# A change to a kernel

A Trainium2 kernel in Tile. Each change is traced through the code before it is run; then its result is given, and at the end why.

## The inputs

From the reference program:

~~~python
D_MODEL = 1024
BATCH = 1
SEQ = 512
DEPTH = 1
DEC_BATCH = 8
DEC_SEQ = 4
PAST_LEN = 4096
PAGE_SIZE = 128
LRU_WIDTH = D_MODEL // 2
LRU_HEADS = 8
LRU_HEAD_DIM = LRU_WIDTH // LRU_HEADS
LRU_CONV = 4
LRU_C = 8.0
SC_WIDTH = D_MODEL // 2
SC_CONV = 3
SSM_WIDTH = D_MODEL // 2
SSM_GROUP = 16
SSM_GROUPS = SSM_WIDTH // SSM_GROUP
SSM_STATE = 64
N_BRANCH = 3
D_FF = 4 * D_MODEL
N_IN = 2 * LRU_WIDTH + 3 * SC_WIDTH + SSM_WIDTH + N_BRANCH * D_MODEL
SPLITS = [LRU_WIDTH, 2 * LRU_WIDTH, 2 * LRU_WIDTH + SC_WIDTH, 2 * LRU_WIDTH + 2 * SC_WIDTH,
          2 * LRU_WIDTH + 3 * SC_WIDTH, 2 * LRU_WIDTH + 3 * SC_WIDTH + SSM_WIDTH]
ALPHA = (2 * DEPTH) ** 0.25
BETA = (8 * DEPTH) ** -0.25
LN_EPS = 1e-5
kernel_name = "hybrid_rglru_shortconv_s5_step"
F32 = jnp.float32
_first_inputs = setup_inputs
_narrow_inputs = setup_inputs
~~~

## The kernel

This version passes the check below. Parts that the changes do not touch are left out, as marked.

~~~python
import math
from contextlib import ExitStack
import numpy as np
import concourse.bass as bass
import concourse.tile as tile
from concourse import mybir
from concourse._compat import with_exitstack
from concourse.masks import make_identity
F32 = mybir.dt.float32
F32R = mybir.dt.float32r
I32 = mybir.dt.int32
AF = mybir.ActivationFunctionType
ALU = mybir.AluOpType
MUL, ADD, SUB = ALU.mult, ALU.add, ALU.subtract
D = 1024
NB, NS = 8, 4
TS = NB * NS
TP = 512
T = TS + TP
H2 = T // 2
HA = TS + TP // 2
HB = TP // 2
KT = D // 128
NCH = T // 4
ALPHA = 2.0 ** 0.25
EPS = 1e-5
MAGIC = 12582912.0
DFF = 4096
NG = DFF // 512
RAHEAD = 2
W2 = 1
AH1 = 4
CP = {}
# ... lines 34 to 39 left out
NCP = _o
ST = {"lc": 0, "lh": 108, "sc": 144, "sr": 216, "si": 360}
NST = 504
def z_blocks():
    us = [20, 21, 22, 23]
    xy = [b for c in range(4) for b in (c, 4 + c)]
    sb = [8, 9, 10, 11]
    cs = [b for c in range(4) for b in (12 + c, 16 + c)]
    return us, xy, sb, cs
@with_exitstack
def kernel_body(ctx: ExitStack, tc: tile.TileContext, I, O):
    nc = tc.nc
    V, S, G, PE = nc.vector, nc.scalar, nc.gpsimd, nc.tensor
    const = ctx.enter_context(tc.tile_pool(name="const", bufs=1))
    slot = ctx.enter_context(tc.tile_pool(name="slot", bufs=14))
    rawp = ctx.enter_context(tc.tile_pool(name="rawp", bufs=3))
    wp = ctx.enter_context(tc.tile_pool(name="wp", bufs=4))
    tp_ = ctx.enter_context(tc.tile_pool(name="tmp", bufs=4))
    small = ctx.enter_context(tc.tile_pool(name="small", bufs=6))
    psb = ctx.enter_context(tc.tile_pool(name="psb", bufs=4, space=bass.MemoryType.PSUM))
    ph1 = ExitStack()
    s1 = ph1.enter_context(tc.tile_pool(name="s1", bufs=1))
    s2 = ph1.enter_context(tc.tile_pool(name="s2", bufs=2))
    def stile(dt=F32, shape=(128, 4, T), name="s"):
        return slot.tile(list(shape), dt, tag="s", name=name)
    def ttile(n=T, name="t"):
        return tp_.tile([128, n], F32, tag="t", name=name)
    def big():
        return psb.tile([128, 2, 512], F32, tag="big", name="big")
    def flat(ps):
        return ps[:, :, 0:H2]
    def two(ap):
        return ap.rearrange("p (h n) -> p h n", h=2)
    NSUB = I["w"].shape[0]
    wst = {"raw": 0, "sub": 0, "r": {}, "hl": {}, "wp2": None, "cnt": -1, "ahead": 2, "lim": NSUB}
    def w_load(i):
        r = rawp.tile([128, 1024], F32, tag="raw", name="raw")
        nc.sync.dma_start(out=r, in_=I["w"][i])
        wst["r"][i] = r
    def w_raw(i):
        while wst["raw"] <= min(i + RAHEAD, NSUB - 1):
            w_load(wst["raw"])
            wst["raw"] += 1
    def w_split(i):
        w_raw(i)
        r = wst["r"].pop(i)
        h, l = wtile()
        S.copy(h, r)
        V.tensor_tensor(l, r, h.bitcast(F32), op=SUB)
        wst["hl"][i] = (h, l)
    def wtile():
        pool = wp
        if wst["wp2"] is not None:
            wst["cnt"] += 1
            if wst["cnt"] % (4 + W2) >= 4:
                pool = wst["wp2"]
        h = pool.tile([128, 1024], F32R, tag="wh", name="wh")
        l = pool.tile([128, 1024], F32R, tag="wl", name="wl")
        return h, l
    def wget(i, ahead=None):
        ahead = wst["ahead"] if ahead is None else ahead
        while wst["sub"] <= min(i + ahead, wst["lim"] - 1):
            w_split(wst["sub"])
            wst["sub"] += 1
        return wst["hl"].pop(i)
    cur = [0]
    def wnext(ahead=None):
        r = wget(cur[0], ahead)
        cur[0] += 1
        return r
    def mm3(pairs, first, last, wh, wl, xh, xl):
        for oi, (w, x) in enumerate(((wh, xh), (wh, xl), (wl, xh))):
            for out, a, b in pairs:
                PE.matmul(out, w, x[:, a:b], start=first and oi == 0, stop=last and oi == 2)
    HALVES = ((0, H2), (H2, T))
    PHALVES = ((0, HA), (HA, T))
    def outs_flat(ps):
        return [(ps[:, h, 0:H2], h * H2, (h + 1) * H2) for h in range(2)]
    def outs_p(ps):
        return [(ps[:, 0, 0:HA], 0, HA), (ps[:, 1, TS:HA], HA, T)]
    warm = const.tile([128, 1], F32, name="warm")
# ... lines 121 to 123 left out
    xh = [stile(F32R, name="xh") for _ in range(2)]
    xl = [stile(F32R, name="xl") for _ in range(2)]
    cp = const.tile([128, NCP], F32, name="cp")
    gw = const.tile([128, 2, 4, 128], F32, name="gw")
    def C(n, a=0, b=None):
        o, w = CP[n]
        return cp[:, o + a:o + (w if b is None else b)]
    st = const.tile([128, NST], F32, name="st")
# ... lines 132 to 136 left out
    UW = 384
    wu = {}
    for q in range(4):
        r = rawp.tile([128, 1024], F32, tag="raw", name="raw")
# ... lines 141 to 147 left out
        h = wp.tile([128, 1024], F32R, tag="wh", name="wh")
        l = wp.tile([128, 1024], F32R, tag="wl", name="wl")
# ... lines 150 to 161 left out
    ident = const.tile([128, 128], F32, name="ident")
    make_identity(nc, ident)
    def X(k):
        return xh[k // 4][:, k % 4], xl[k // 4][:, k % 4]
    U = stile(shape=(128, 16, NCH), name="U")
    us_t = stile(shape=(128, 4, 4, NCH), name="us_t")
    def us_evac(ct, ps):
        for h in range(2):
            src = ps[:, h, 0:H2].rearrange("p (n s) -> p s n", s=4)
            dst = us_t[:, ct, :, h * (NCH // 2):(h + 1) * (NCH // 2)]
            (S.copy if h else V.tensor_copy)(dst, src)
# ... lines 173 to 181 left out
    for ct in range(3):
        us_evac(ct, ups[ct])
    def tt(e, o, a, b, op):
        e.tensor_tensor(o, a, b, op=op)
    def ts(e, o, a, s0, s1_, op0, op1=None):
        if op1 is None:
            e.tensor_scalar(o, a, s0, None, op0=op0)
        else:
            e.tensor_scalar(o, a, s0, s1_, op0=op0, op1=op1)
    def ptile(n, name, dt=F32):
        return const.tile([128, n], dt, name=name)
    scr = {"o": 0}
    def stemp(n):
        o = scr["o"]
        scr["o"] += n
        return scr["t"][:, o:o + n]
    def precise_exp(dst, v, n, name):
        k = stemp(n)
        r = stemp(n)
# ... lines 201 to 213 left out
    P = {}
    def params():
# ... lines 216 to 235 left out
        V.scalar_tensor_tensor(sp, sp, 2.0, sq, op0=MUL, op1=ADD)
# ... lines 237 to 264 left out
        sn = const.tile([128, 8, 16], F32, name="sn")
        cn = const.tile([128, 8, 16], F32, name="cn")
# ... lines 267 to 295 left out
        A_r = const.tile([128, 16, 4], F32, name="A_r")
        A_i = const.tile([128, 16, 4], F32, name="A_i")
        F_r = const.tile([128, 16, 4], F32, name="F_r")
        F_i = const.tile([128, 16, 4], F32, name="F_i")
        u1, u2 = stemp(16), stemp(16)
        def cmul(orr, oi, ar, ai, br, bi):
            tt(V, u1, ar, br, MUL)
            tt(V, u2, ai, bi, MUL)
            tt(V, orr, u1, u2, SUB)
            tt(V, u1, ar, bi, MUL)
            tt(V, u2, ai, br, MUL)
            tt(V, oi, u1, u2, ADD)
# ... lines 308 to 354 left out
    Y = stile(shape=(128, 16, NCH), name="Y")
    zc = stile(shape=(128, 4, 4, NCH), name="zc")
    SU = {}
    ssr = const.tile([128, 16, NB], F32, name="ssr")
    ssi = const.tile([128, 16, NB], F32, name="ssi")
    def ssm_pre(u):
        j0 = 2 * u
        bc = s1.tile([128, 2, 4, 32], F32, tag="bc", name="bc", bufs=2)
        nc.sync.dma_start(out=bc, in_=I["bc"][:, j0:j0 + 2])
        wt = s1.tile([128, 2, 2, 4, 32], F32, tag="wt", name="wt")
        oo = s2.tile([128, 2, 2, 4, 32], F32, tag="oo", name="oo")
        t1 = s1.tile([128, 2, 4, 32], F32, tag="xc", name="sp1")
        t2 = s1.tile([128, 2, 4, 32], F32, tag="xd", name="sp2")
        nci = s2.tile([128, 2, 32], F32, tag="nci", name="nci")
        sh = [128, 2, 4, 32]
        def cb(x):
            return x[:, j0:j0 + 2].unsqueeze(3).to_broadcast(sh)
        def bb(i):
            return bc[:, :, i].unsqueeze(2).to_broadcast(sh)
# ... lines 374 to 389 left out
    def ssm_a(u):
# ... lines 391 to 398 left out
        W = s1.tile([128, 2, 2, 128], F32, tag="W", name="W")
# ... lines 400 to 404 left out
        M = s1.tile([128, 2, 128], F32, tag="M", name="M")
# ... lines 406 to 417 left out
    def ssm_b(u):
        q = SU[u]
        W = q["W"]
# ... lines 421 to 430 left out
        sr, si = sps[0][:, :, NB:], sps[1][:, :, NB:]
        er, ei = P["E_r"][:, j0:j0 + 2], P["E_i"][:, j0:j0 + 2]
        X_ = s1.tile([128, 2, 2, 128], F32, tag="X", name="X")
        a = s1.tile([128, 2, 128], F32, tag="xa", name="xa")
        b = s1.tile([128, 2, 128], F32, tag="xb", name="xb")
        c = s1.tile([128, 2, 128], F32, tag="xc", name="xc")
        d = s1.tile([128, 2, 128], F32, tag="xd", name="xd")
# ... lines 438 to 447 left out
        HP = s2.tile([128, 2, 2, 137], F32, tag="HP", name="HP")
# ... lines 449 to 460 left out
    def ssm_c(u):
        q = SU.pop(u)
        M, oo, HP = q["M"], q["oo"], q["HP"]
        b = big()
        y = b[:, 0, 0:2 * NCH].rearrange("p (j n) -> p j n", j=2)
        for j in range(2):
            PE.matmul(y[:, j], M[:, j], U[:, 2 * u + j], start=True, stop=False)
            PE.matmul(y[:, j], oo[:, 0, j].rearrange("p s c -> p (s c)"), HP[:, 0, j, 0:NCH], start=False, stop=False)
            PE.matmul(y[:, j], oo[:, 1, j].rearrange("p s c -> p (s c)"), HP[:, 1, j, 0:NCH], start=False, stop=True)
        S.activation(Y[:, 2 * u:2 * u + 2], y, AF.Gelu_apprx_tanh)
    def z_move(jj):
        for s in range(4):
            nc.sync.dma_start(out=zc[32 * jj:32 * jj + 32, :, s], in_=Y[32 * s:32 * s + 32, jj:16:4])
    def ssm_state():
        a4r = P["A_r"][:, :, 3].unsqueeze(2).to_broadcast([128, 16, NB])
        a4i = P["A_i"][:, :, 3].unsqueeze(2).to_broadcast([128, 16, NB])
        h0r = C("h0r").rearrange("p (j b) -> p j b", j=16)
        h0i = C("h0i").rearrange("p (j b) -> p j b", j=16)
        a = s1.tile([128, 16, NB], F32, tag="xa", name="fa")
        b = s1.tile([128, 16, NB], F32, tag="xb", name="fb")
        tt(G, a, a4r, h0r, MUL)
        tt(G, b, a4i, h0i, MUL)
        tt(G, a, a, b, SUB)
        tt(G, st_sr[:, :, 0:NB], a, ssr, ADD)
        tt(G, a, a4r, h0i, MUL)
        tt(G, b, a4i, h0r, MUL)
        tt(G, a, a, b, ADD)
        tt(G, st_si[:, :, 0:NB], a, ssi, ADD)
    def z_tile(outs):
        h, l = wnext()
        for k in range(KT):
            a, b = X(k)
            sl = slice(k * 128, k * 128 + 128)
            mm3(outs, k == 0, k == KT - 1, h[:, sl], l[:, sl], a, b)
    ps = big()
    z_tile(outs_flat(ps))
    us_evac(3, ps)
    params()
    def u_move(jj):
        for sx in range(4):
            nc.sync.dma_start(out=U[32 * sx:32 * sx + 32, jj:16:4], in_=us_t[32 * jj:32 * jj + 32, :, sx])
    SL, SH_, SSC = C("slc"), C("slh"), C("ssc")
    aT = stile(name="aT")
    bx = stile(name="bx")
    gy = stile(name="gy")
    xcs = {}
    def a_conv(ct, ps):
        xp = ttile(571, "xp")
        xs = xp[:, 0:56].rearrange("p (b k) -> p b k", b=NB)
        V.tensor_copy(xs[:, :, 0:3], SL[:, 24 * ct:24 * ct + 24].rearrange("p (b k) -> p b k", b=NB))
        V.memset(xp[:, 56:59], 0.0)
        S.copy(xs[:, :, 3:7], ps[:, 0, 0:TS].rearrange("p (b s) -> p b s", b=NB))
        S.copy(two(xp[:, 59:571]), ps[:, :, TS:HA])
        S.copy(st_lc[:, ct, 0:NB], xs[:, :, 4:7])
        S.copy(st_lc[:, ct, NB], xp[:, 568:571])
        def w(k):
            return C("caw", 4 * k + ct, 4 * k + ct + 1)
        acc = ttile(568, "cacc")
        V.tensor_scalar(acc, xp[:, 0:568], w(0), C("cab", ct, ct + 1), op0=MUL, op1=ADD)
        for k in (1, 2):
            V.scalar_tensor_tensor(acc, xp[:, k:568 + k], w(k), acc, op0=MUL, op1=ADD)
        xc = ttile(T, "xc")
        V.scalar_tensor_tensor(xc[:, 0:TS].rearrange("p (b s) -> p b s", b=NB), xs[:, :, 3:7], w(3),
                               acc[:, 0:56].rearrange("p (b k) -> p b k", b=NB)[:, :, 0:4], op0=MUL, op1=ADD)
        V.scalar_tensor_tensor(xc[:, TS:T], xp[:, 59:571], w(3), acc[:, 56:568], op0=MUL, op1=ADD)
        xcs[ct] = xc
# ... lines 527 to 541 left out
    AQ = {}
    def a_sqrt():
        AQ["q"] = stile(name="q")
        S.activation(AQ["q"], aT, AF.Sqrt, scale=-1.0)
    def a_coef(ct):
        r = ttile(T, "r")
        ts(G, r, aT[:, ct], -1.0, 1.0, MUL, ADD)
        V.reciprocal(r, r)
        ts(G, aT[:, ct], r, 2.0, -1.0, MUL, ADD)
        tt(V, r, r, AQ["q"][:, ct], MUL)
        tt(V, bx[:, ct], bx[:, ct], r, MUL)
    def a_scan():
        tm = s1.tile([128, 4, NB], F32, tag="tm", name="tm")
        prev = C("slh").rearrange("p (c b) -> p c b", c=4)
        for s in range(4):
            tt(V, tm, aT[:, :, s:TS:4], prev, MUL)
            prev = bx[:, :, s:TS:4]
            tt(V, prev, tm, prev, ADD)
        S.copy(st_lh[:, :, 0:NB], prev)
        for ct in range(4):
            V.tensor_tensor_scan(bx[:, ct, TS:T], aT[:, ct, TS:T], bx[:, ct, TS:T], 0.0, op0=MUL, op1=ADD)
        S.copy(st_lh[:, :, NB:NB + 1], bx[:, :, T - 1:T])
        AQ["ah"], AQ["al"] = stile(F32R, name="ah"), stile(F32R, name="al")
    def a_out(ct):
        ah, al = AQ["ah"], AQ["al"]
        tt(V, gy[:, ct], gy[:, ct], bx[:, ct], MUL)
        S.copy(ah[:, ct], gy[:, ct])
        tt(V, al[:, ct], gy[:, ct], ah[:, ct].bitcast(F32), SUB)
    side = {}
    def at(i, f, *a):
        side.setdefault(i, []).append((f, a))
    def run_side(i):
        for f, a in side.pop(i, []):
            f(*a)
    U0 = 13
    for u in range(8):
        at(U0 + 2 * u - 3, ssm_pre, u)
        at(U0 + 2 * u, ssm_a, u)
        at(U0 + 2 * u + 1, ssm_b, u)
        at(U0 + 2 * u + 3, ssm_c, u)
    for jj in range(4):
        at(1 + jj, u_move, jj)
        at(U0 + 18 + jj, z_move, jj)
    for ct in range(4):
# ... lines 586 to 589 left out
    side[9].insert(0, (a_sqrt, ()))
    at(13, a_scan)
    at(U0 + 18, ssm_state)
    ti = 0
    for ct in range(4):
        ps = big()
# ... lines 596 to 599 left out
        ps = big()
# ... lines 601 to 605 left out
    for ct in range(4):
        ps = big()
# ... lines 608 to 611 left out
    bh, bl = stile(F32R, name="bh"), stile(F32R, name="bl")
    for ct in range(4):
        ps = big()
# ... lines 615 to 620 left out
        ps = big()
# ... lines 622 to 631 left out
        def w(k):
            return C("cbw", 4 * k + ct, 4 * k + ct + 1)
# ... lines 634 to 643 left out
        run_side(ti)
        ti += 1
    m = [stile(name="m") for _ in range(2)]
    def k4(ps_outs, W, c, kh, kl):
        h, l = W
        for k in range(4):
            sl = slice(k * 256 + c * 128, k * 256 + c * 128 + 128)
            mm3(ps_outs, k == 0, k == 3, h[:, sl], l[:, sl], kh[:, k], kl[:, k])
    def merge(kh, kl, first, out=None):
        nonlocal ti
        W = None
        for mt in range(8):
            g = big()
            z_tile(outs_flat(g))
            if mt % 2 == 0:
                W = wnext()
            p = big()
            k4(outs_flat(p), W, mt % 2, kh, kl)
            th = ttile(T, "th")
            S.activation(two(th), flat(g), AF.Tanh, scale=0.5)
            dst = m[mt // 4][:, mt % 4]
            if first:
                V.scalar_tensor_tensor(two(dst), two(th), 1.0, flat(p), op0=ADD, op1=MUL)
            else:
                V.scalar_tensor_tensor(two(th), two(th), 1.0, flat(p), op0=ADD, op1=MUL)
                tt(G if out is None else V, dst, dst, th, ADD)
            if out is not None:
                hd, ld = (t[mt // 4][:, mt % 4] for t in out)
                S.mul(hd, dst, 0.5)
                V.scalar_tensor_tensor(ld, dst, 0.5, hd.bitcast(F32), op0=MUL, op1=SUB)
            run_side(ti)
            ti += 1
    merge(bh, bl, True)
    merge(AQ["ah"], AQ["al"], False)
    for i in sorted(side):
        run_side(i)
    ph1.close()
    srp = ctx.enter_context(tc.tile_pool(name="srp", bufs=1))
    upp = ctx.enter_context(tc.tile_pool(name="upp", bufs=1))
    wst["wp2"] = ctx.enter_context(tc.tile_pool(name="wp2", bufs=W2))
    wst["ahead"] = 2 + W2
    zf = zc.rearrange("p c s n -> p c (s n)")
    zh, zl = stile(F32R, name="zh"), stile(F32R, name="zl")
    for ct in range(4):
        S.copy(zh[:, ct], zf[:, ct])
        tt(V, zl[:, ct], zf[:, ct], zh[:, ct].bitcast(F32), SUB)
    ch, cl = stile(F32R, name="ch"), stile(F32R, name="cl")
    W = None
    for ct in range(4):
        if ct % 2 == 0:
            W = wnext()
        ps = big()
        k4(outs_flat(ps), W, ct % 2, zh, zl)
        th = ttile(T, "th")
        S.activation(two(th), flat(ps), AF.Tanh, bias=P["hb"][:, 8 + ct:9 + ct], scale=0.5)
        V.scalar_tensor_tensor(th, th, 1.0, zf[:, ct], op0=ADD, op1=MUL)
        tv = th.rearrange("p (s n) -> p n s", s=4)
        cv, dv = (t[:, ct].rearrange("p (n s) -> p n s", s=4) for t in (ch, cl))
        S.mul(cv, tv, 0.5)
        V.scalar_tensor_tensor(dv, tv, 0.5, cv.bitcast(F32), op0=MUL, op1=SUB)
    mh = [stile(F32R, name="mh") for _ in range(2)]
    ml = [stile(F32R, name="ml") for _ in range(2)]
    merge(ch, cl, False, (mh, ml))
    nc.sync.dma_start(out=O["st"], in_=st)
    x1 = [stile(name="x1") for _ in range(2)]
    for a in range(2):
# ... lines 710 to 713 left out
    x1l = [stile(F32R, name="x1l") for _ in range(2)]
    def pair_ap(t, mp, a, b):
        return t[mp // 2][:, 2 * (mp % 2):2 * (mp % 2) + 2, a:b]
    TOK = ((0, 32), (32, 160), (160, 288), (288, 416), (416, 544))
    L = {}
    epst = const.tile([128, 1], F32, name="epst")
    V.memset(epst, EPS)
    l1g = const.tile([128, 8], F32, name="l1g")
    ts(V, l1g, C("l1g"), -0.5, None, MUL)
    def ln_T(t):
        c0, c1 = TOK[t]
        n = c1 - c0
        tp = big()
        for ft in range(8):
            o = 128 * (ft % 4)
            PE.transpose(tp[0:n, ft // 4, o:o + 128], x1[ft // 4][:, ft % 4, c0:c1], ident)
        bs = small.tile([128, 2, 6], F32, tag="bs", name="bs")
        for h in range(2):
            V.bn_stats(bs[0:n, h], tp[0:n, h])
        L[t] = [n, tp, bs]
    def ln_rstd(n, bs):
        mv = small.tile([128, 2], F32, tag="mv", name="mv")
        V.bn_aggr(mv[0:n], bs[0:n])
        rs = small.tile([128, 4], F32, tag="rs", name="rs")
        v, y, q, nm = (rs[0:n, i:i + 1] for i in range(4))
        mu = mv[0:n, 0:1]
        S.activation(y, mv[0:n, 1:2], AF.Sqrt, bias=epst[0:n])
        ts(V, v, mv[0:n, 1:2], EPS, None, ADD)
        V.reciprocal(y, y)
        V.scalar_tensor_tensor(q, y, v, y, op0=MUL, op1=MUL)
        V.scalar_tensor_tensor(y, q, 3.0, y, op0=SUB, op1=MUL)
        return mu, y, nm
    def ln1_N(t):
        n, tp, bs = L[t]
        mu, y, nm = ln_rstd(n, bs)
        V.scalar_tensor_tensor(nm, mu, -1.0, y, op0=MUL, op1=MUL)
        xn = stile(shape=(128, 2, 512), name="xn")
        S.activation(xn[0:n], tp[0:n], AF.Identity, bias=nm, scale=y)
        L[t] = [n, xn]
# ... lines 753 to 769 left out
    def kmm(outs, W, nk, kw, c, xs, k0, K):
        h, l = W
        for k in range(nk):
            sl = slice(k * kw + c, k * kw + c + 128)
            kk = k0 + k
            mm3(outs, kk == 0, kk == K - 1, h[:, sl], l[:, sl], xs[0][kk // 4][:, kk % 4], xs[1][kk // 4][:, kk % 4])
    def tokmm(out, W, xs, k0, K, c0, first):
        h, l = W
        for k in range(2):
            kk = k0 + k
            xa, xb = (x[kk // 4][:, kk % 4, c0:c0 + 128] for x in xs)
            sl = slice(512 * k, 512 * k + 512)
            for oi, (x, w) in enumerate(((xa, h), (xa, l), (xb, h))):
                PE.matmul(out, x, w[:, sl], start=first and kk == 0 and oi == 0, stop=kk == K - 1 and oi == 2)
    def wo_A():
        for mp in range(4):
            ps = big()
            for e in range(2):
                kmm([(ps[:, e, 0:HA], 0, HA)], wnext(), KT, 128, 0, (mh, ml), 0, KT)
            r = pair_ap(x1, mp, 0, HA)
            V.scalar_tensor_tensor(r, r, ALPHA, ps[:, :, 0:HA], op0=MUL, op1=ADD)
    bsB = [small.tile([128, 2, 6], F32, tag="bs", name="bs") for _ in range(2)]
    wob = {}
    def wo_B(i):
# ... lines 794 to 796 left out
        W = wnext()
# ... lines 798 to 816 left out
    def up_tile(g, f, lo, hi):
        if g not in fs:
            fs[g] = ([stile(F32R, name="fh")], [stile(F32R, name="fl")])
        fh, fl = fs[g][0][0], fs[g][1][0]
        ps = big()
        t = ttile(T, "rl")
        tv = t[:, 0:hi - lo]
        if hi - lo == T:
            kmm(outs_flat(ps), wnext(), KT, 128, 0, (x1h, x1l), 0, KT)
            S.activation(two(tv), flat(ps), AF.Relu)
        else:
            kmm([(ps[:, 0, 0:hi - lo], lo, hi)], wnext(), KT, 128, 0, (x1h, x1l), 0, KT)
            S.activation(tv, ps[:, 0, 0:hi - lo], AF.Relu)
        tt(V, tv, tv, tv, MUL)
        S.copy(fh[:, f, lo:hi], tv)
        tt(V, fl[:, f, lo:hi], tv, fh[:, f, lo:hi].bitcast(F32), SUB)
# ... lines 833 to 838 left out
    for i in range(8):
        up_tile(i // 4, i % 4, HA, T)
    X1 = [[t[i] for t in (x1h, x1l)] for i in range(2)]
    N1, N2 = slice(0, H2), slice(H2, T)
    Tt = [stile(F32R, shape=(128, 2, 4, H2), name="Tt") for _ in range(4)]
    def t_make():
        sr = srp.tile([128, 2, 4, H2], F32, tag="sr", name="sr")
        u, v = sr[:, 0], sr[:, 1]
        def put(i, t):
            S.copy(Tt[i][:, 0], t)
            V.tensor_tensor(Tt[i][:, 1], t, Tt[i][:, 0].bitcast(F32), op=SUB)
        tt(V, u, x1[0][:, :, N2], x1[0][:, :, N1], SUB)
        put(0, u)
        tt(V, v, x1[1][:, :, N2], u, SUB)
        put(1, v)
        tt(V, u, x1[1][:, :, N2], x1[0][:, :, N2], SUB)
        put(2, u)
        tt(V, v, x1[1][:, :, N1], v, SUB)
        put(3, v)
    def B(i, n):
        return [x[:, :, n] for x in X1[i]]
    def Tx(i):
        return [Tt[i][:, 0], Tt[i][:, 1]]
    wq = {"prep": [], "n": 0, "live": 0, "t": []}
    def pump():
        while wq["live"] < 4 + W2 and wq["n"] < len(wq["prep"]):
            wq["t"].append(wq["prep"][wq["n"]]())
            wq["n"] += 1
            wq["live"] += 1
    def take():
        pump()
        return wq["t"].pop(0)
    def done():
        wq["live"] -= 1
        pump()
    def raw(i, j):
        w_raw(j)
        return wst["r"][i]
    def split(src, n=1024):
        h, l = wtile()
        S.copy(h[:, 0:n], src)
        V.tensor_tensor(l[:, 0:n], src, h[:, 0:n].bitcast(F32), op=SUB)
        return h, l
    def add_plain(i):
        wq["prep"].append(lambda: split(raw(i, i)))
    def add_pair(i):
        sd = {}
        def p_s():
            a, b = raw(i, i), raw(i + 1, i)
            sr = srp.tile([128, 2048], F32, tag="sr", name="sr")
            A11, A12, A21, A22 = a[:, 0:512], a[:, 512:], b[:, 0:512], b[:, 512:]
            S1, S2, S3, S4 = (sr[:, 512 * q:512 * q + 512] for q in range(4))
            tt(G, S1, A21, A22, ADD)
            tt(G, S2, S1, A11, SUB)
            tt(G, S3, A11, A21, SUB)
            tt(G, S4, A12, S2, SUB)
            sd["s"] = sr
            return split(sr[:, 0:1024])
        wq["prep"] += [lambda: split(raw(i, i)), p_s, lambda: split(sd["s"][:, 1024:]),
                       lambda: split(raw(i + 1, i)[:, 512:], 512)]
    def prod(out, W, o, x):
        h, l = W
        for k in range(4):
            sl = slice(o + 128 * k, o + 128 * k + 128)
            for oi, (w, y) in enumerate(((h, x[0]), (h, x[1]), (l, x[0]))):
                PE.matmul(out, w[:, sl], y[:, k], start=k == 0 and oi == 0, stop=k == 3 and oi == 2)
    def up_pair(g, q):
        if g not in fs:
            fs[g] = ([stile(F32R, name="fh")], [stile(F32R, name="fl")])
        fh, fl = fs[g][0][0], fs[g][1][0]
        t = [ttile(T, "rl") for _ in range(2)]
        uu = upp.tile([128, 4, H2], F32, tag="uu", name="uu")
        p1, u2, u3, u4 = (uu[:, i] for i in range(4))
        def mk():
            return big()[:, 0, 0:H2]
        P1 = mk()
        Wa = take()
        prod(P1, Wa, 0, B(0, N1))
        S.copy(p1, P1)
        Ws = take()
        P5 = mk()
        prod(P5, Ws, 0, Tx(0))
        P6 = mk()
        prod(P6, Ws, 512, Tx(1))
        done()
        tt(V, u2, P6, p1, ADD)
        tt(V, u4, P5, u2, ADD)
        Wt = take()
        P7 = mk()
        prod(P7, Wt, 0, Tx(2))
        tt(V, u3, P7, u2, ADD)
        tt(V, t[1][:, N2], P7, u4, ADD)
        P4 = mk()
        Wz = take()
        prod(P4, Wz, 0, Tx(3))
        done()
        tt(V, t[1][:, N1], P4, u3, ADD)
        P2 = mk()
        prod(P2, Wa, 512, B(1, N1))
        done()
        tt(V, t[0][:, N1], P2, p1, ADD)
        P3 = mk()
        prod(P3, Wt, 512, B(1, N2))
        done()
        tt(V, t[0][:, N2], P3, u4, ADD)
        for e in range(2):
            f, v = 2 * q + e, t[e]
            S.activation(v, v, AF.Relu)
            S.activation(v, v, AF.Square)
            S.copy(fh[:, f], v)
            tt(V, fl[:, f], v, fh[:, f].bitcast(F32), SUB)
    def down_mp(g, mp, W):
        for e in range(2):
            ps = big()
            kmm(outs_flat(ps), W, 4, 256, 128 * e, fs[g], 0, 4)
            dst = two(x1[mp // 2][:, 2 * (mp % 2) + e])
            V.scalar_tensor_tensor(dst, dst, ALPHA if g == 0 else 1.0, flat(ps), op0=MUL, op1=ADD)
    t_make()
    base = cur[0]
# ... lines 958 to 963 left out
    for g in range(2, NG):
        for q in range(2):
            for mp in (2 * q, 2 * q + 1):
                down_mp(g - 2, mp, take())
                done()
            up_pair(g, q)
        fs.pop(g - 2)
    cur[0] = base
    def downh(Ws, g, a, b, ln=()):
        n = b - a
        for mp in range(4):
            ps = big()
            for e in range(2):
                kmm([(ps[:, e, 0:n], a, b)], Ws[mp], 4, 256, 128 * e, fs[g], 0, 4)
            r = pair_ap(x1, mp, a, b)
            V.tensor_tensor(r, r, ps[:, :, 0:n], op=ADD)
            if mp < len(ln):
                ln_T(ln[mp])
                ln2_N(ln[mp])
# ... lines 983 to 1002 left out
    def wslot():
        i = cur[0]
        cur[0] += 1
        assert wst["sub"] == i
        w_raw(i)
        wst["sub"] += 1
        r = wst["r"].pop(i)
        t = stile(F32R, shape=(128, 2, 1024), name="w7")
        S.copy(t[:, 0], r)
        V.tensor_tensor(t[:, 1], r, t[:, 0].bitcast(F32), op=SUB)
        return t[:, 0], t[:, 1]
    def toklast(out, c, c0):
        for e in range(2):
            h, l = W7[2 * c + e]
            for k in range(4):
                xa, xb = (x[0][:, k, c0:c0 + 128] for x in fs[g7])
                sl = slice(256 * k, 256 * k + 256)
                for oi, (x, w) in enumerate(((xa, h), (xa, l), (xb, h))):
                    PE.matmul(out[:, 256 * e:256 * e + 256], x, w[:, sl], start=False, stop=e == 1 and k == 3 and oi == 2)
# ... lines 1022 to 1032 left out
    for t in (3, 4):
        c0, c1 = TOK[t]
        ps = [big() for _ in range(2)]
        bs = small.tile([128, 2, 6], F32, tag="bs", name="bs")
# ... lines 1037 to 1043 left out
def _layout(i):
    f = np.float32
    def A(n):
        return np.asarray(i[n], dtype=f)
    x = np.concatenate([A("x_sample").reshape(TS, D), A("x_prompt").reshape(TP, D)], axis=0)
    xT = x.T.reshape(KT, 128, T).transpose(1, 0, 2)
    w_in = A("w_in")[0]
    def k8(w, cols):
        return w[:, cols].reshape(8, 128, -1).transpose(1, 0, 2).reshape(128, -1)
    def blk(w, b):
        return k8(w, slice(128 * b, 128 * b + 128))
    def k4(w, c):
        return w[:, 256 * c:256 * c + 256].reshape(4, 128, 256).transpose(1, 0, 2).reshape(128, 1024)
    us, xy, sb, cs = z_blocks()
    subs = []
    u3 = w_in[:, 128 * us[0]:128 * us[0] + 384].reshape(4, 2, 128, 384).transpose(0, 2, 1, 3).reshape(4, 128, 768)
    for q in range(4):
        subs.append(np.concatenate([u3[q], np.zeros((128, 256), f)], axis=1))
# ... lines 1062 to 1064 left out
    pj = {"a": A("proj_a")[0], "b": A("proj_b")[0], "c": A("proj_c")[0]}
    def merge(base, p):
        for mt in range(8):
            subs.append(blk(w_in, base + mt))
            if mt % 2 == 0:
                subs.append(k4(p, mt // 2))
    merge(32, pj["b"])
    merge(24, pj["a"])
# ... lines 1073 to 1075 left out
    merge(40, pj["c"])
# ... lines 1077 to 1084 left out
    def ups(g):
        for b in range(4):
            subs.append(blk(mu, 4 * g + b))
    def downs(g):
        for c in range(4):
            subs.append(k4(md[512 * g:512 * g + 512], c))
    for _ in range(2):
# ... lines 1092 to 1102 left out
    def fm(v):
        return v.reshape(-1, 128).T
    def gp(v):
        return v.reshape(16, 128).T
    cols = {
# ... lines 1108 to 1116 left out
        "d": np.tile(A("ssm_d")[0].reshape(16, 32).T, (4, 1)),
# ... lines 1118 to 1139 left out
def _unlayout(y, st):
    lc = st[:, 0:108].reshape(128, 4, 9, 3).transpose(2, 3, 1, 0).reshape(9, 3, 512)
    lh = st[:, 108:144].reshape(128, 4, 9).transpose(2, 1, 0).reshape(9, 512)
    sc = st[:, 144:216].reshape(128, 4, 9, 2).transpose(2, 3, 1, 0).reshape(9, 2, 512)
    sr = st[:, 216:360].reshape(128, 16, 9).transpose(2, 1, 0).reshape(9, 32, 64)
    si = st[:, 360:504].reshape(128, 16, 9).transpose(2, 1, 0).reshape(9, 32, 64)
    ys, yp = y[:TS].reshape(NB, NS, D), y[TS:].reshape(1, TP, D)
    states = (lc, lh, sc, sr, si)
    return (yp, ys) + tuple(np.ascontiguousarray(s[8:9][None]) for s in states) + \
        tuple(np.ascontiguousarray(s[0:8][None]) for s in states)
def kernel(**inputs):
# ... lines 1151 to 1155 left out
    I = {k: nc.dram_tensor(f"in_{k}_dram", v.shape, F32, kind="ExternalInput").ap() for k, v in lay.items()}
    O = {
        "y": nc.dram_tensor("out_0_dram", (T, D), F32, kind="ExternalOutput").ap(),
        "st": nc.dram_tensor("out_1_dram", (128, NST), F32, kind="ExternalOutput").ap(),
# ... lines 1160 to 1165 left out
~~~

## The check

Each version is built for the chip and then run in the instruction-level simulator with its race detector on. The run must end, and the outputs must be finite and agree with the reference within bounds. A version can fail by a data race, a semaphore race, a deadlock, NaN or inf, wrong values, a read of memory that it has not written, or a refusal by the build. The simulator fills memory that was never written with NaN and refuses most reads of bytes that still belong to an earlier tile. Tile gives a tile its slot at its first write; tiles of one tag take their slots in the order in which the code first writes them, while other ready work may be reordered; a deadlock over slots is found when the kernel is built.

## Change 1, to the kernel above

~~~diff
--- before.py
+++ after.py
@@ -30,6 +30,11 @@
 RAHEAD = 2
 W2 = 1
 AH1 = 4
+UA = [13, 15, 17, 19, 21, 22, 24, 25]
+UB = [a + 1 for a in UA]
+UC = [a + (2 if a > 18 else 3) for a in UA]
+UP = [max(a - 3, UB[i - 2] if i > 1 else 0) for i, a in enumerate(UA)]
+K4_FIRST = {"a": (3,), "c": ()}
 CP = {}
 _o = 0
 for _n, _w in (("caw", 16), ("cab", 4), ("gxb", 4), ("gab", 4), ("lam", 4), ("cbw", 12), ("glb", 4),
@@ -71,7 +76,7 @@
     def two(ap):
         return ap.rearrange("p (h n) -> p h n", h=2)
     NSUB = I["w"].shape[0]
-    wst = {"raw": 0, "sub": 0, "r": {}, "hl": {}, "wp2": None, "cnt": -1, "ahead": 2, "lim": NSUB}
+    wst = {"raw": 0, "sub": 0, "r": {}, "hl": {}, "wp2": None, "cnt": -1, "ahead": 2, "lim": 38}
     def w_load(i):
         r = rawp.tile([128, 1024], F32, tag="raw", name="raw")
         nc.sync.dma_start(out=r, in_=I["w"][i])
@@ -80,19 +85,20 @@
         while wst["raw"] <= min(i + RAHEAD, NSUB - 1):
             w_load(wst["raw"])
             wst["raw"] += 1
-    def w_split(i):
+    def w_split(i, pool=None):
         w_raw(i)
         r = wst["r"].pop(i)
-        h, l = wtile()
+        h, l = wtile(pool)
         S.copy(h, r)
         V.tensor_tensor(l, r, h.bitcast(F32), op=SUB)
         wst["hl"][i] = (h, l)
-    def wtile():
-        pool = wp
-        if wst["wp2"] is not None:
-            wst["cnt"] += 1
-            if wst["cnt"] % (4 + W2) >= 4:
-                pool = wst["wp2"]
+    def wtile(pool=None):
+        if pool is None:
+            pool = wp
+            if wst["wp2"] is not None:
+                wst["cnt"] += 1
+                if wst["cnt"] % (4 + W2) >= 4:
+                    pool = wst["wp2"]
         h = pool.tile([128, 1024], F32R, tag="wh", name="wh")
         l = pool.tile([128, 1024], F32R, tag="wl", name="wl")
         return h, l
@@ -352,8 +358,7 @@
             tt(G, b, ei, cb, MUL)
             tt(G, E_i[:, :, n:2 * n], a, b, ADD)
         P.update(E_r=E_r, E_i=E_i)
-    Y = stile(shape=(128, 16, NCH), name="Y")
-    zc = stile(shape=(128, 4, 4, NCH), name="zc")
+    ZC, YT = [], []
     SU = {}
     ssr = const.tile([128, 16, NB], F32, name="ssr")
     ssi = const.tile([128, 16, NB], F32, name="ssi")
@@ -467,10 +472,16 @@
             PE.matmul(y[:, j], M[:, j], U[:, 2 * u + j], start=True, stop=False)
             PE.matmul(y[:, j], oo[:, 0, j].rearrange("p s c -> p (s c)"), HP[:, 0, j, 0:NCH], start=False, stop=False)
             PE.matmul(y[:, j], oo[:, 1, j].rearrange("p s c -> p (s c)"), HP[:, 1, j, 0:NCH], start=False, stop=True)
+        if not YT:
+            YT.append(stile(shape=(128, 16, NCH), name="Y"))
+        Y = YT[0]
         S.activation(Y[:, 2 * u:2 * u + 2], y, AF.Gelu_apprx_tanh)
     def z_move(jj):
+        if not ZC:
+            ZC.append(stile(shape=(128, 4, 4, NCH), name="zc"))
+        zc = ZC[0]
         for s in range(4):
-            nc.sync.dma_start(out=zc[32 * jj:32 * jj + 32, :, s], in_=Y[32 * s:32 * s + 32, jj:16:4])
+            nc.sync.dma_start(out=zc[32 * jj:32 * jj + 32, :, s], in_=YT[0][32 * s:32 * s + 32, jj:16:4])
     def ssm_state():
         a4r = P["A_r"][:, :, 3].unsqueeze(2).to_broadcast([128, 16, NB])
         a4i = P["A_i"][:, :, 3].unsqueeze(2).to_broadcast([128, 16, NB])
@@ -561,27 +572,26 @@
         for ct in range(4):
             V.tensor_tensor_scan(bx[:, ct, TS:T], aT[:, ct, TS:T], bx[:, ct, TS:T], 0.0, op0=MUL, op1=ADD)
         S.copy(st_lh[:, :, NB:NB + 1], bx[:, :, T - 1:T])
-        AQ["ah"], AQ["al"] = stile(F32R, name="ah"), stile(F32R, name="al")
     def a_out(ct):
-        ah, al = AQ["ah"], AQ["al"]
         tt(V, gy[:, ct], gy[:, ct], bx[:, ct], MUL)
-        S.copy(ah[:, ct], gy[:, ct])
-        tt(V, al[:, ct], gy[:, ct], ah[:, ct].bitcast(F32), SUB)
+        if ct == 0:
+            AQ["ah"], AQ["al"] = stile(F32R, name="ah"), stile(F32R, name="al")
+        S.copy(AQ["ah"][:, ct], gy[:, ct])
+        tt(V, AQ["al"][:, ct], gy[:, ct], AQ["ah"][:, ct].bitcast(F32), SUB)
     side = {}
     def at(i, f, *a):
         side.setdefault(i, []).append((f, a))
     def run_side(i):
         for f, a in side.pop(i, []):
             f(*a)
-    U0 = 13
     for u in range(8):
-        at(U0 + 2 * u - 3, ssm_pre, u)
-        at(U0 + 2 * u, ssm_a, u)
-        at(U0 + 2 * u + 1, ssm_b, u)
-        at(U0 + 2 * u + 3, ssm_c, u)
+        at(UP[u], ssm_pre, u)
+        at(UA[u], ssm_a, u)
+        at(UB[u], ssm_b, u)
+        at(UC[u], ssm_c, u)
     for jj in range(4):
         at(1 + jj, u_move, jj)
-        at(U0 + 18 + jj, z_move, jj)
+        at(30 + jj, z_move, jj)
     for ct in range(4):
         at(2 * ct + 2, a_gate, ct)
         at(9 + ct, a_coef, ct)
@@ -589,7 +599,8 @@
     at(2, etable)
     side[9].insert(0, (a_sqrt, ()))
     at(13, a_scan)
-    at(U0 + 18, ssm_state)
+    at(UB[7], ssm_state)
+    at(UC[7], lambda: x_load())
     ti = 0
     for ct in range(4):
         ps = big()
@@ -643,13 +654,139 @@
         tt(V, bl[:, ct], vv, bh[:, ct].bitcast(F32), SUB)
         run_side(ti)
         ti += 1
+    N1, N2 = slice(0, H2), slice(H2, T)
+    X0 = [[t[i] for t in (xh, xl)] for i in range(2)]
+    xq = []
+    def x_load():
+        for i in range(2):
+            xq.append(stile(name="xq"))
+            nc.sync.dma_start(out=xq[i], in_=I["xT"][:, 4 * i:4 * i + 4])
+    def t_put(t):
+        d = stile(F32R, shape=(128, 2, 4, H2), name="Tt")
+        S.copy(d[:, 0], t)
+        V.tensor_tensor(d[:, 1], t, d[:, 0].bitcast(F32), op=SUB)
+        return d
+    def t_sum(i):
+        a, b = xq
+        d, e = ((a, N1), (a, N2), (b, N2), (b, N1))[i], ((a, N2), (b, N2), (b, N2), (b, N1))[i]
+        f = (d, d, (a, N1), (b, N2))[i]
+        d, e, f = (x[:, :, n] for x, n in (d, e, f))
+        tt(V, d, e, f, SUB)
+    def t_puts():
+        a, b = xq
+        return [t_put(x[:, :, n]) for x, n in ((a, N1), (b, N2), (a, N2), (b, N1))]
+    def t_make(x):
+        sr = srp.tile([128, 2, 4, H2], F32, tag="sr", name="sr")
+        u, v = sr[:, 0], sr[:, 1]
+        tt(V, u, x[0][:, :, N2], x[0][:, :, N1], SUB)
+        r = [t_put(u)]
+        tt(V, v, x[1][:, :, N2], u, SUB)
+        r.append(t_put(v))
+        tt(V, u, x[1][:, :, N2], x[0][:, :, N2], SUB)
+        r.append(t_put(u))
+        tt(V, v, x[1][:, :, N1], v, SUB)
+        r.append(t_put(v))
+        return r
+    wq = {"prep": [], "n": 0, "live": 0, "t": [], "cap": 4 + W2, "pool": {}, "free": []}
+    def pump():
+        while wq["live"] < wq["cap"] and wq["n"] < len(wq["prep"]):
+            wq["t"].append(wq["prep"][wq["n"]]())
+            wq["n"] += 1
+            wq["live"] += 1
+        if wq["n"] == len(wq["prep"]):
+            while wq["live"] < wq["cap"] and wst["sub"] < wst["lim"]:
+                w_split(wst["sub"], wq["free"].pop(0))
+                wst["sub"] += 1
+                wq["live"] += 1
+    def take():
+        pump()
+        return wq["t"].pop(0)
+    def done(W):
+        wq["live"] -= 1
+        wq["free"].append(wq["pool"].pop(id(W[0])))
+        pump()
+    def raw(i, j):
+        w_raw(j)
+        return wst["r"][i]
+    def split(src, n=1024):
+        pool = wq["free"].pop(0)
+        h, l = wtile(pool)
+        wq["pool"][id(h)] = pool
+        S.copy(h[:, 0:n], src)
+        V.tensor_tensor(l[:, 0:n], src, h[:, 0:n].bitcast(F32), op=SUB)
+        return h, l
+    def ready(i):
+        W = wst["hl"].pop(i)
+        wq["pool"][id(W[0])] = wq["free"].pop(-1)
+        return W
+    def add_plain(i):
+        wq["prep"].append(lambda: ready(i) if i in wst["hl"] else split(raw(i, i)))
+    def add_pair(i):
+        sd = {}
+        def p_s():
+            a, b = raw(i, i), raw(i + 1, i)
+            sr = srp.tile([128, 2048], F32, tag="sr", name="sr")
+            A11, A12, A21, A22 = a[:, 0:512], a[:, 512:], b[:, 0:512], b[:, 512:]
+            S1, S2, S3, S4 = (sr[:, 512 * q:512 * q + 512] for q in range(4))
+            tt(G, S1, A21, A22, ADD)
+            tt(G, S2, S1, A11, SUB)
+            tt(G, S3, A11, A21, SUB)
+            tt(G, S4, A12, S2, SUB)
+            sd["s"] = sr
+            return split(sr[:, 0:1024])
+        wq["prep"] += [lambda: split(raw(i, i)), p_s, lambda: split(sd["s"][:, 1024:]),
+                       lambda: split(raw(i + 1, i)[:, 512:], 512)]
+    def prod(out, W, o, x):
+        h, l = W
+        for k in range(4):
+            sl = slice(o + 128 * k, o + 128 * k + 128)
+            for oi, (w, y) in enumerate(((h, x[0]), (h, x[1]), (l, x[0]))):
+                PE.matmul(out, w[:, sl], y[:, k], start=k == 0 and oi == 0, stop=k == 3 and oi == 2)
+    def pair7(X, Tt):
+        t = [ttile(T, "rl") for _ in range(2)]
+        uu = upp.tile([128, 4, H2], F32, tag="uu", name="uu")
+        p1, u2, u3, u4 = (uu[:, i] for i in range(4))
+        def Tx(i):
+            return [Tt[i][:, 0], Tt[i][:, 1]]
+        def mk():
+            return big()[:, 0, 0:H2]
+        P1, P2 = mk(), mk()
+        Wa = take()
+        prod(P1, Wa, 0, [x[:, :, N1] for x in X[0]])
+        S.copy(p1, P1)
+        prod(P2, Wa, 512, [x[:, :, N1] for x in X[1]])
+        done(Wa)
+        tt(V, t[0][:, N1], P2, p1, ADD)
+        Ws = take()
+        P6 = mk()
+        prod(P6, Ws, 512, Tx(1))
+        tt(V, u2, P6, p1, ADD)
+        P5 = mk()
+        prod(P5, Ws, 0, Tx(0))
+        done(Ws)
+        tt(V, u4, P5, u2, ADD)
+        Wt = take()
+        P7 = mk()
+        prod(P7, Wt, 0, Tx(2))
+        tt(V, u3, P7, u2, ADD)
+        tt(V, t[1][:, N2], P7, u4, ADD)
+        P3 = mk()
+        prod(P3, Wt, 512, [x[:, :, N2] for x in X[1]])
+        done(Wt)
+        tt(V, t[0][:, N2], P3, u4, ADD)
+        P4 = mk()
+        Wz = take()
+        prod(P4, Wz, 0, Tx(3))
+        done(Wz)
+        tt(V, t[1][:, N1], P4, u3, ADD)
+        return t
     m = [stile(name="m") for _ in range(2)]
     def k4(ps_outs, W, c, kh, kl):
         h, l = W
         for k in range(4):
             sl = slice(k * 256 + c * 128, k * 256 + c * 128 + 128)
             mm3(ps_outs, k == 0, k == 3, h[:, sl], l[:, sl], kh[:, k], kl[:, k])
-    def merge(kh, kl, first, out=None):
+    def merge_b(kh, kl):
         nonlocal ti
         W = None
         for mt in range(8):
@@ -661,28 +798,92 @@
             k4(outs_flat(p), W, mt % 2, kh, kl)
             th = ttile(T, "th")
             S.activation(two(th), flat(g), AF.Tanh, scale=0.5)
-            dst = m[mt // 4][:, mt % 4]
-            if first:
-                V.scalar_tensor_tensor(two(dst), two(th), 1.0, flat(p), op0=ADD, op1=MUL)
-            else:
-                V.scalar_tensor_tensor(two(th), two(th), 1.0, flat(p), op0=ADD, op1=MUL)
-                tt(G if out is None else V, dst, dst, th, ADD)
-            if out is not None:
-                hd, ld = (t[mt // 4][:, mt % 4] for t in out)
-                S.mul(hd, dst, 0.5)
-                V.scalar_tensor_tensor(ld, dst, 0.5, hd.bitcast(F32), op0=MUL, op1=SUB)
+            V.scalar_tensor_tensor(two(M_(mt)), two(th), 1.0, flat(p), op0=ADD, op1=MUL)
             run_side(ti)
             ti += 1
-    merge(bh, bl, True)
-    merge(AQ["ah"], AQ["al"], False)
-    for i in sorted(side):
-        run_side(i)
+    def merge7(kh, kl, k4f, pl, out=None):
+        nonlocal ti
+        def prj():
+            W = take()
+            r = []
+            for e in range(2):
+                r.append(big())
+                k4(outs_flat(r[e]), W, e, kh, kl)
+            done(W)
+            return r
+        for q in range(4):
+            if q in k4f:
+                ps = prj()
+                t = pair7(X0, Tt0)
+            elif q in pl:
+                ps, t, g = [], [ttile(T, "t") for _ in range(2)], []
+                for e in range(2):
+                    g.append(big())
+                    W = take()
+                    for k in range(KT):
+                        sl = slice(k * 128, k * 128 + 128)
+                        mm3(outs_flat(g[e]), k == 0, k == KT - 1, W[0][:, sl], W[1][:, sl], *X(k))
+                    done(W)
+                    S.copy(two(t[e]), flat(g[e]))
+                ps = prj()
+            else:
+                t = pair7(X0, Tt0)
+                ps = prj()
+            for e in range(2):
+                mt = 2 * q + e
+                th, mm = t[e], M_(mt)
+                S.activation(th, th, AF.Tanh, scale=0.5)
+                V.scalar_tensor_tensor(two(th), two(th), 1.0, flat(ps[e]), op0=ADD, op1=MUL)
+                if out is None:
+                    tt(G, mm, mm, th, ADD)
+                else:
+                    tt(V, th, mm, th, ADD)
+                    hd, ld = (x[mt // 4][:, mt % 4] for x in out)
+                    S.mul(hd, th, 0.5)
+                    V.scalar_tensor_tensor(ld, th, 0.5, hd.bitcast(F32), op0=MUL, op1=SUB)
+                run_side(ti)
+                ti += 1
+    def M_(mt):
+        return m[mt // 4][:, mt % 4]
+    merge_b(bh, bl)
     ph1.close()
     srp = ctx.enter_context(tc.tile_pool(name="srp", bufs=1))
     upp = ctx.enter_context(tc.tile_pool(name="upp", bufs=1))
     wst["wp2"] = ctx.enter_context(tc.tile_pool(name="wp2", bufs=W2))
-    wst["ahead"] = 2 + W2
-    zf = zc.rearrange("p c s n -> p c (s n)")
+    base = cur[0]
+    wst["lim"] = NSUB
+    def add_merge(k4f, pl=()):
+        nonlocal base
+        for q in range(4):
+            if q in pl:
+                for e in range(3):
+                    add_plain(base + e)
+            elif q in k4f:
+                add_plain(base)
+                add_pair(base + 1)
+            else:
+                add_pair(base)
+                add_plain(base + 2)
+            base += 3
+    wst["sub"] = base + 26
+    add_merge(K4_FIRST["a"], (0,))
+    for _ in range(2):
+        add_plain(base)
+        base += 1
+    add_merge(K4_FIRST["c"])
+    cur[0] = base
+    wq["cap"] = 2
+    wq["free"] = [wst["wp2"]] * W2 + [wp] * 4
+    pump()
+    wq["cap"] = 4 + W2
+    for i in range(4):
+        t_sum(i)
+    Tt0 = t_puts()
+    xq.clear()
+    merge7(AQ["ah"], AQ["al"], K4_FIRST["a"], (0,))
+    for i in sorted(side):
+        run_side(i)
+    zf = ZC[0].rearrange("p c s n -> p c (s n)")
     zh, zl = stile(F32R, name="zh"), stile(F32R, name="zl")
     for ct in range(4):
         S.copy(zh[:, ct], zf[:, ct])
@@ -691,19 +892,22 @@
     W = None
     for ct in range(4):
         if ct % 2 == 0:
-            W = wnext()
+            W = take()
+        zt = ttile(T, "zt")
+        tt(G, zt, zh[:, ct].bitcast(F32), zl[:, ct].bitcast(F32), ADD)
         ps = big()
         k4(outs_flat(ps), W, ct % 2, zh, zl)
+        if ct % 2:
+            done(W)
         th = ttile(T, "th")
         S.activation(two(th), flat(ps), AF.Tanh, bias=P["hb"][:, 8 + ct:9 + ct], scale=0.5)
-        V.scalar_tensor_tensor(th, th, 1.0, zf[:, ct], op0=ADD, op1=MUL)
+        V.scalar_tensor_tensor(th, th, 1.0, zt, op0=ADD, op1=MUL)
         tv = th.rearrange("p (s n) -> p n s", s=4)
         cv, dv = (t[:, ct].rearrange("p (n s) -> p n s", s=4) for t in (ch, cl))
         S.mul(cv, tv, 0.5)
         V.scalar_tensor_tensor(dv, tv, 0.5, cv.bitcast(F32), op0=MUL, op1=SUB)
-    mh = [stile(F32R, name="mh") for _ in range(2)]
-    ml = [stile(F32R, name="ml") for _ in range(2)]
-    merge(ch, cl, False, (mh, ml))
+    mh, ml = ([stile(F32R, name=n) for _ in range(2)] for n in ("mh", "ml"))
+    merge7(ch, cl, K4_FIRST["c"], (), (mh, ml))
     nc.sync.dma_start(out=O["st"], in_=st)
     x1 = [stile(name="x1") for _ in range(2)]
     for a in range(2):
@@ -839,108 +1043,12 @@
     for i in range(8):
         up_tile(i // 4, i % 4, HA, T)
     X1 = [[t[i] for t in (x1h, x1l)] for i in range(2)]
-    N1, N2 = slice(0, H2), slice(H2, T)
-    Tt = [stile(F32R, shape=(128, 2, 4, H2), name="Tt") for _ in range(4)]
-    def t_make():
-        sr = srp.tile([128, 2, 4, H2], F32, tag="sr", name="sr")
-        u, v = sr[:, 0], sr[:, 1]
-        def put(i, t):
-            S.copy(Tt[i][:, 0], t)
-            V.tensor_tensor(Tt[i][:, 1], t, Tt[i][:, 0].bitcast(F32), op=SUB)
-        tt(V, u, x1[0][:, :, N2], x1[0][:, :, N1], SUB)
-        put(0, u)
-        tt(V, v, x1[1][:, :, N2], u, SUB)
-        put(1, v)
-        tt(V, u, x1[1][:, :, N2], x1[0][:, :, N2], SUB)
-        put(2, u)
-        tt(V, v, x1[1][:, :, N1], v, SUB)
-        put(3, v)
-    def B(i, n):
-        return [x[:, :, n] for x in X1[i]]
-    def Tx(i):
-        return [Tt[i][:, 0], Tt[i][:, 1]]
-    wq = {"prep": [], "n": 0, "live": 0, "t": []}
-    def pump():
-        while wq["live"] < 4 + W2 and wq["n"] < len(wq["prep"]):
-            wq["t"].append(wq["prep"][wq["n"]]())
-            wq["n"] += 1
-            wq["live"] += 1
-    def take():
-        pump()
-        return wq["t"].pop(0)
-    def done():
-        wq["live"] -= 1
-        pump()
-    def raw(i, j):
-        w_raw(j)
-        return wst["r"][i]
-    def split(src, n=1024):
-        h, l = wtile()
-        S.copy(h[:, 0:n], src)
-        V.tensor_tensor(l[:, 0:n], src, h[:, 0:n].bitcast(F32), op=SUB)
-        return h, l
-    def add_plain(i):
-        wq["prep"].append(lambda: split(raw(i, i)))
-    def add_pair(i):
-        sd = {}
-        def p_s():
-            a, b = raw(i, i), raw(i + 1, i)
-            sr = srp.tile([128, 2048], F32, tag="sr", name="sr")
-            A11, A12, A21, A22 = a[:, 0:512], a[:, 512:], b[:, 0:512], b[:, 512:]
-            S1, S2, S3, S4 = (sr[:, 512 * q:512 * q + 512] for q in range(4))
-            tt(G, S1, A21, A22, ADD)
-            tt(G, S2, S1, A11, SUB)
-            tt(G, S3, A11, A21, SUB)
-            tt(G, S4, A12, S2, SUB)
-            sd["s"] = sr
-            return split(sr[:, 0:1024])
-        wq["prep"] += [lambda: split(raw(i, i)), p_s, lambda: split(sd["s"][:, 1024:]),
-                       lambda: split(raw(i + 1, i)[:, 512:], 512)]
-    def prod(out, W, o, x):
-        h, l = W
-        for k in range(4):
-            sl = slice(o + 128 * k, o + 128 * k + 128)
-            for oi, (w, y) in enumerate(((h, x[0]), (h, x[1]), (l, x[0]))):
-                PE.matmul(out, w[:, sl], y[:, k], start=k == 0 and oi == 0, stop=k == 3 and oi == 2)
+    Tt1 = t_make(x1)
     def up_pair(g, q):
         if g not in fs:
             fs[g] = ([stile(F32R, name="fh")], [stile(F32R, name="fl")])
         fh, fl = fs[g][0][0], fs[g][1][0]
-        t = [ttile(T, "rl") for _ in range(2)]
-        uu = upp.tile([128, 4, H2], F32, tag="uu", name="uu")
-        p1, u2, u3, u4 = (uu[:, i] for i in range(4))
-        def mk():
-            return big()[:, 0, 0:H2]
-        P1 = mk()
-        Wa = take()
-        prod(P1, Wa, 0, B(0, N1))
-        S.copy(p1, P1)
-        Ws = take()
-        P5 = mk()
-        prod(P5, Ws, 0, Tx(0))
-        P6 = mk()
-        prod(P6, Ws, 512, Tx(1))
-        done()
-        tt(V, u2, P6, p1, ADD)
-        tt(V, u4, P5, u2, ADD)
-        Wt = take()
-        P7 = mk()
-        prod(P7, Wt, 0, Tx(2))
-        tt(V, u3, P7, u2, ADD)
-        tt(V, t[1][:, N2], P7, u4, ADD)
-        P4 = mk()
-        Wz = take()
-        prod(P4, Wz, 0, Tx(3))
-        done()
-        tt(V, t[1][:, N1], P4, u3, ADD)
-        P2 = mk()
-        prod(P2, Wa, 512, B(1, N1))
-        done()
-        tt(V, t[0][:, N1], P2, p1, ADD)
-        P3 = mk()
-        prod(P3, Wt, 512, B(1, N2))
-        done()
-        tt(V, t[0][:, N2], P3, u4, ADD)
+        t = pair7(X1, Tt1)
         for e in range(2):
             f, v = 2 * q + e, t[e]
             S.activation(v, v, AF.Relu)
@@ -953,7 +1061,8 @@
             kmm(outs_flat(ps), W, 4, 256, 128 * e, fs[g], 0, 4)
             dst = two(x1[mp // 2][:, 2 * (mp % 2) + e])
             V.scalar_tensor_tensor(dst, dst, ALPHA if g == 0 else 1.0, flat(ps), op0=MUL, op1=ADD)
-    t_make()
+    wq["live"] = 0
+    wq["free"] = [wp] * 4 + [wst["wp2"]] * W2
     base = cur[0]
     for g in range(2, NG):
         for q in range(2):
@@ -964,8 +1073,9 @@
     for g in range(2, NG):
         for q in range(2):
             for mp in (2 * q, 2 * q + 1):
-                down_mp(g - 2, mp, take())
-                done()
+                W = take()
+                down_mp(g - 2, mp, W)
+                done(W)
             up_pair(g, q)
         fs.pop(g - 2)
     cur[0] = base
@@ -1063,17 +1173,20 @@
     for b in xy + sb + cs:
         subs.append(blk(w_in, b))
     pj = {"a": A("proj_a")[0], "b": A("proj_b")[0], "c": A("proj_c")[0]}
-    def merge(base, p):
-        for mt in range(8):
-            subs.append(blk(w_in, base + mt))
-            if mt % 2 == 0:
-                subs.append(k4(p, mt // 2))
+    def merge(base, p, k4f=None):
+        for q in range(4):
+            z = [blk(w_in, base + 2 * q), blk(w_in, base + 2 * q + 1)]
+            w4 = [k4(p, q)]
+            if k4f is None:
+                subs.extend(z[:1] + w4 + z[1:])
+            else:
+                subs.extend(w4 + z if q in k4f else z + w4)
     merge(32, pj["b"])
-    merge(24, pj["a"])
+    merge(24, pj["a"], K4_FIRST["a"])
     glu = A("glu_w")[0]
     for c in range(2):
         subs.append(k4(glu, c))
-    merge(40, pj["c"])
+    merge(40, pj["c"], K4_FIRST["c"])
     wo = A("w_out")[0]
     for b in range(8):
         subs.append(blk(wo, b))
~~~

### Trace

1. Hunks in order.
 - Step tables `UA/UB/UC/UP` and `K4_FIRST` are added. `lim` becomes 38. `w_split`/`wtile` take a pool.
 - `Y` and `zc` (tag "s", 14 slots) become lazy, and `ah`/`al` move to `a_out`.
 - The side schedule moves, and `x_load` joins step `UC[7]`.
 - The seven-product code (`t_put`, `pump`, `pair7`) moves up. New are `xq`, `Tt0` and `wq["free"]`, which names wp (4 slots) or wp2 (1).
 - `merge` splits into `merge_b` and `merge7`, and `ph1.close()` comes before merge a.
 - The GLU reads `zt` instead of `zf`, and the line setting `ahead` to 3 goes.
 - The FFN reuses `pair7`, and `_layout` reorders merge weights.

2. Weight indices. The printed subs are 4 for `u3`, 20 for `xy + sb + cs`, and one unseen line 1062, presumably block `us[3]`. That puts merge b at 25..36, so base = 37. The last `wget(36)` with ahead 2 splits to min(38, 37) = 37, so `hl` holds 37. `wst["sub"] = base + 26` = 63 matches 12 + 2 + 12.

3. First pump. `free` = [wp2, wp, wp, wp, wp]. Prep 0 is `ready(37)`, which pops a wp from the end; 37 was indeed split in wp. Prep 1 splits 38 in wp2. Cap 2 stops there with three wp free. The first `take()` fills 39, 40 and S1/S2 of 40/41. Each `done(W)` returns the pool recorded under `id(W[0])`, and the tuple stays alive until then, so ids cannot collide. Live plus free stays 5.

4. Raw tiles (3 slots). `p_s` for pair 40 reads `raw(40,40)` and `raw(41,40)`, with 42 loaded. Loading 43 happens in `split(raw(41,41))`, traced after `p_s`, so the slot of 40 is released by an earlier reader. The single `sr` slot is refilled only after `split(sd["s"][:, 1024:])` of the pair before. No cycle.

5. Does take order match layout? For a, q = 0 is z, z, w4 against three `add_plain` and the `pl` branch. q = 1, 2 are a pair then w4. q = 3 is w4 then a pair, and `prj()` comes first there. For c all are pair then w4. Within `pair7` the takes are Wa, Ws, Wt, Wz, the prep order. They agree.

6. Algebra of `t_sum`. i=0: a.N1 = B12 - B11 = T1. i=1: a.N2 = B22 - B12 = T3. i=2: b.N2 = B22 - T1 = T2. i=3: b.N1 = B21 - T2. `t_puts` lists a.N1, b.N2, a.N2, b.N1, that is T1, T2, T3, B21-T2, the order that `t_make` gives. The in-place operands coincide exactly with the output. VectorE's 2×_2P overlap warning in the Trainium skill concerns single-source ops with partial overlap, so it does not reach these. `pair7` keeps every offset and sum of the old `up_pair`.

7. Side schedule. `UB` = 14,16,18,20,22,23,25,26; `UC` = 16,18,20,21,23,24,26,27; `UP` = 10,12,14,16,18,20,22,23.
 - Step 14 runs b(0) then pre(2). Step 22 runs b(4), a(5), pre(6). Step 27 runs c(7), then `x_load`.
 - W (one slot): a(5) comes after b(4) and a(7) after b(6).
 - M (one slot): a(5) at 22 is traced before c(4) at 23, but c(4) needs only M(4) and HP(4), both earlier. HP (two slots): b(2) at 18 follows c(0) at 16.
 - The parts of `ssm_pre`, `ssm_a` and `ssm_b` that are left out stay unjudged.

8. Does everything in s1/s2 run before `ph1.close()`? The z blocks number 8 + 4 + 8 = 20, and merge b adds 8, giving steps 20..27 if each z block advances `ti`; some increments are unseen. Then c(7) and `x_load` at 27 run inside merge b, and `ssm_state` at 26 too. Only `z_move` at 30..33 remains, in slot tiles. `xq` is filled before `t_sum`.

9. Slot count around `t_puts`. After merge b: xh/xl 4, Y, m 2, ah, al = 9, plus xq 2 = 11. `bh`, `bl` and `U` have had their last reads. Three `Tt` make 14. The fourth would be the fifteenth, yet the third put is the last read of `xq[0]`, so that slot frees first. `zc` at step 30 then makes 4 + 4 + Y + 2 + 2 + 1 = 14. It closes exactly.

10. GLU. 4 + 4 + m 2 + zc + ah + al = 13, and `zh` is the fourteenth. `zl` waits for ah/al, whose last readers are earlier `prj()` matmuls. `zt` replaces later reads of zc by `zh + zl`, so zc frees after the split loop, and ch and cl reach 14. GpSimd reads only SBUF here, both operands bitcast to F32, and the sum restores the split value.

11. Merge c is tighter. At mt = 4: x 4, Tt 4, `m[1]`, ch, cl, mh0, ml0 = 13; mh1 is 14, ml1 is 15. Is that a deadlock? ml1 can take a slot when x or Tt ends, at the q = 3 products. Those need two "t" tiles: q = 2 holds two of four. They need PSUM: the q = 2 `ps` tiles are released by `scalar_tensor_tensor` into th, ahead of the blocked write. They need weights and `uu`: neither depends on ml1. Since ready work may pass the blocked write, x and Tt end and ml1 gets a slot. No cycle, though the stall is real.

12. PSUM in `pair7`: P1 and P2 with two held `ps` (a, q = 3) are four tiles of four. P6 waits for P1's copy or P2's add, neither of which needs P6. Each product opens with `start` on its own tile, so no two groups share a bank.

13. After merge c the tail of `pump` splits up to five weights from 63 into named free pools. `wget` takes them from `hl` in order and then splits 68 onward. One wp2 tile in five fits its single slot. `wq["live"]` and `free` are reset before the FFN loop.

14. The same tail can act at the end of the FFN loop, where `wslot` has `assert wst["sub"] == i`. With `lim` = NSUB there it could split past that point. `lim` existed before with initial value NSUB, so left-out lines evidently set it, and they are not shown. This stays an open risk, not a finding.

15. Names: `M_`, `x_load` and `N1` are bound before their calls. `I["xT"]` is used as [128, 8, T], the shape `_layout` prints for `xT`; its key is in left-out lines.

16. Weighing: no race, wrong index or certain cycle was found. The riskiest access is the ml1 slot in merge c, closed by the q = 3 `prod` reads that release x and Tt. Next is the split limit near `wslot`. The forecast is a pass, with a deadlock or a build stop as the residual.

Verdict before the run: it passes the check (chance of passing: 76 in 100).

### Result

The version passed the check.

## Why change 1 passed

A near version deadlocked:

~~~text
DeadlockException: Deadlock detected!
Tile m_2285 (needed by I-2960, InstTensorScalarPtr from kernel.py::800) is waiting for a slot of tag 's' of pool 'slot' (bufs=14); all of that tag's slots are held by E_i_781, E_r_780, U_155, Y_1914, bh_1442, bl_1443, gy_565, m_2284, xh_87, xh_88, xl_89, xl_90, xq_2437, xq_2439.
Tile M_3123 (needed by I-3124, InstMemset from kernel.py::411) is waiting for a slot of tag 'M' (without tag= or offset=, a tile's tag is its name) of pool 's1' (bufs=1); all of that tag's slots are held by M_2980.
[cut]
~~~

From that version to this one (the hunks that bear on the fault; 18 others are left out):

~~~diff
--- before.py
+++ after.py
@@ -35,6 +35,5 @@
 UC = [a + (2 if a > 18 else 3) for a in UA]
 UP = [max(a - 3, UB[i - 2] if i > 1 else 0) for i, a in enumerate(UA)]
-XL, TSUM, ASP = 20, 22, (26, 26, 27, 27)
-K4F = {"a": (0, 3), "c": ()}
+K4_FIRST = {"a": (3,), "c": ()}
 CP = {}
 _o = 0
@@ -514,6 +514,5 @@
     aT = stile(name="aT")
     bx = stile(name="bx")
-    gyr = stile(F32R, name="gy")
-    gy = gyr.bitcast(F32)
+    gy = stile(name="gy")
     xcs = {}
     def a_conv(ct, ps):
@@ -576,10 +575,8 @@
     def a_out(ct):
         tt(V, gy[:, ct], gy[:, ct], bx[:, ct], MUL)
-    def a_split(ct):
         if ct == 0:
-            AQ["ah"] = stile(F32R, name="ah")
-        ah = AQ["ah"]
-        S.copy(ah[:, ct], gy[:, ct])
-        tt(V, gyr[:, ct], gy[:, ct], ah[:, ct].bitcast(F32), SUB)
+            AQ["ah"], AQ["al"] = stile(F32R, name="ah"), stile(F32R, name="al")
+        S.copy(AQ["ah"][:, ct], gy[:, ct])
+        tt(V, AQ["al"][:, ct], gy[:, ct], AQ["ah"][:, ct].bitcast(F32), SUB)
     side = {}
     def at(i, f, *a):
@@ -604,8 +601,5 @@
     at(13, a_scan)
     at(UB[7], ssm_state)
-    at(XL, lambda: x_load())
-    for i in range(4):
-        at(TSUM + i, lambda i=i: t_sum(i))
-        at(ASP[i], a_split, i)
+    at(UC[7], lambda: x_load())
     ti = 0
     for ct in range(4):
~~~

The place where the near version stopped is the second `m`, first written at `mt` = 4 of `merge_b`, step 24 by the trace's count. Tag "s" has 14 slots.

In the near version, `x_load` stood at `XL` = 20, so both `xq` came ahead of that write in the tag's order. The message lists exactly 14 holders: the two `xq`, the first `m`, `gy`, `bh`, `bl`, `E_r`, `E_i`, `U`, `Y` and four x tiles. `E_r` and `E_i` are read until `ssm_b(7)` at 26 and `U` until `ssm_c(7)` at 27; `bh`, `bl` and x are needed through `merge_b`. In the printed code `xq` is freed only by `t_puts`, after it; the near version's call is not shown. The message's second wait, on `M`, ties the stalled SSM work in. The rest is cut, so the link through PSUM "big" tiles and PE work is likely, not printed.

Here `at(UC[7], lambda: x_load())` puts `xq` at 27, after `c(7)` in that step's list. Dropping `xq` leaves 12; `ah` and `al` in place of `gy` make 13; the second `m` makes 14. That assumes `a_out` has finished by then; its step is left out. At 27, `E_r`, `E_i` and `U` have no later reads, so `xq` can get slots.

The rule comes from the message and the statement: slots go at first write, in code order within a tag.

On a chip. No chip run of this version is shown, and a pass in the simulator leaves that open.

The trace in hindsight. Steps 7 and 8 came nearest, placing `x_load` at 27 after `c(7)`. Step 9 counts only "After merge b", so the full moment at the second `m`, with `E_r` and `E_i`, was never counted; the pass was reached partly for other reasons.

Step 4 is false: "Loading 43 happens in `split(raw(41,41))`". The code is `raw(i + 1, i)`, that is `raw(41, 40)`, which loads nothing past 42; 43 and 44 load at `raw(42, 42)`. Step 7 is false: "c(4) needs only M(4) and HP(4)"; it also reads `oo` and `U`, takes a "big" tile and writes `Y`. Step 11 is false in one detail: it has the q = 2 `ps` tiles released "ahead of the blocked write", but `ps[1]` is read at `mt` = 5, which the code places after the first write of ml1 at `mt` = 4, so that release also rests on ready work passing the blocked write. Step 13 is false on the moment: the tail of `pump` does not act "After merge c" but at the `done` calls inside its last group, once the prep list is used up.

Steps 2, 7, 8, 14 and 15 lean on left-out lines. The pass settles the `ml1` wait of step 11 and the `wslot` assert of step 14.

To carry over. When a prefetch into a shared slot tag moves, count the tag's live tiles at every first write after the new position, inside the loop as well as after it, and where they fill all its slots, check that at least one holder's last reader does not wait on that write.
